# A change to a kernel

A Trainium2 kernel in Tile. Each change is traced through the code before it is run; then its result is given, and at the end why.

## The inputs

From the reference program:

~~~python
D_MODEL = 1024
BATCH = 1
SEQ = 256
DEPTH = 2
CTX_LEN = 256
GRID_W = 64
EPS = 1e-6
NEG = -1e30
LB_FLOOR = 1e-30
ML_HEADS = 4
ML_HD = 96
ML_W = ML_HEADS * ML_HD
ML_CHUNK = 64
M_INIT = -1e30
HG_HEADS = 4
HG_DV = 64
HG_DK = 128
HG_W = HG_HEADS * HG_DV
HG_FW = HG_HEADS * HG_DK
HG_CHUNK = 32
DA_HEADS = 4
DA_HD = 48
DA_VD = 2 * DA_HD
DA_W = DA_HEADS * DA_VD
Q_BLOCK = 128
ROPE_BASE = 10000.0
D_MIX = ML_W + HG_W + DA_W
D_FF = ((8 * D_MODEL + 3 * 256 - 1) // (3 * 256)) * 256
IN_SIZES = (ML_W, ML_W, ML_W, ML_W, 2 * ML_HEADS, 2 * ML_HEADS,
            HG_FW, 2 * HG_FW, HG_W, HG_W,
            2 * DA_HEADS * DA_HD, 2 * DA_HEADS * DA_HD, DA_W)
D_IN = sum(IN_SIZES)
kernel_name = 'hybrid_mlstm_hgrn2_diffattn_dit_block'
_drawn_inputs = setup_inputs
def setup_inputs(seed: int = 0) -> dict:
    key = jax.random.key(seed)
    ks = jax.random.split(key, 24)
    f32 = jnp.float32
    L = DEPTH
    D = D_MODEL
    def nrm(k, shape, s):
        return s * jax.random.normal(k, shape, f32)
    return {
        'x': nrm(ks[0], (BATCH, SEQ, D), 1.0),
        'c': nrm(ks[1], (BATCH, D), 1.0),
        'ctx': nrm(ks[2], (BATCH, CTX_LEN, D), 1.0),
        'c_ctx': nrm(ks[3], (D,), 1.0),
        'w_ada': nrm(ks[4], (L, D, 6 * D), 0.5 * D ** -0.5),
        'b_ada': nrm(ks[5], (L, 6 * D), 0.02),
        'g_pre_mix': 1.0 + nrm(ks[6], (L, D), 0.1),
        'g_post_mix': 1.0 + nrm(ks[7], (L, D), 0.1),
        'g_pre_ffn': 1.0 + nrm(ks[8], (L, D), 0.1),
        'g_post_ffn': 1.0 + nrm(ks[9], (L, D), 0.1),
        'w_in': nrm(ks[10], (L, D, D_IN), D ** -0.5),
        'b_in': nrm(ks[11], (L, D_IN), 0.02),
        'w_out': nrm(ks[12], (L, D_MIX, D), D_MIX ** -0.5),
        'ml_f_bias': jnp.linspace(3.0, 6.0, 2 * ML_HEADS, dtype=f32)[None] + nrm(ks[13], (L, 2 * ML_HEADS), 0.1),
        'ml_norm': 1.0 + nrm(ks[14], (L, ML_W), 0.1),
        'hg_lb': nrm(ks[15], (L, 2 * HG_FW), 1.0),
        'hg_norm': 1.0 + nrm(ks[16], (L, HG_W), 0.1),
        'da_lambda': nrm(ks[17], (L, 4, DA_HD), 0.1),
        'da_norm': 1.0 + nrm(ks[18], (L, DA_VD), 0.1),
        'w_ffn_gate': nrm(ks[19], (L, D, D_FF), D ** -0.5),
        'w_ffn_up': nrm(ks[20], (L, D, D_FF), D ** -0.5),
        'w_ffn_down': nrm(ks[21], (L, D_FF, D), D_FF ** -0.5),
    }
def setup_inputs(seed=0):
    import zlib
    import numpy as np
    out = dict(_drawn_inputs(seed))
    spreads = {}
    factors = {}
    for name, (base, spread) in spreads.items():
        noise = np.random.default_rng([zlib.crc32(name.encode()), seed]).standard_normal(out[name].shape)
        drawn = base * np.exp(spread * noise) if base else spread * noise
        out[name] = jnp.asarray(drawn.astype(out[name].dtype))
    for name, factor in factors.items():
        out[name] = (out[name] * factor).astype(out[name].dtype)
    return out
~~~

## The kernel

This version passes the check below. Parts that the changes do not touch are left out, as marked.

~~~python
import math
from contextlib import ExitStack
import numpy as np
import concourse.bass as bass
import concourse.tile as tile
from concourse import mybir
from concourse.masks import make_identity
from concourse._compat import with_exitstack
F32 = mybir.dt.float32
F32R = mybir.dt.float32r
U8 = mybir.dt.uint8
BF16 = mybir.dt.bfloat16
AF = mybir.ActivationFunctionType
ALU = mybir.AluOpType
AX = mybir.AxisListType
P = 128
D = 1024
KD = D // P
DEPTH = 2
EPS = 1e-6
NEG = -1e30
FLOOR = 1e-30
DFF = 2816
ML_H, ML_D = 4, 96
HG_H, HG_V = 4, 64
DA_H, DA_D, DA_V = 4, 48, 96
GRID_W = 64
O_MLQ, O_MLV, O_MLO, O_MLI = 0, 768, 1152, 1536
O_HGQ, O_HGF, O_HGV = 1552, 2064, 3088
O_DAQ, O_DAV = 3600, 4368
C_U, C_L, C_J, C_COS, C_SIN, C_N = 0, 128, 256, 384, 432, 480
LEVELS = (1, 2, 4, 8, 16, 32, 64)
SMALL = 5
def const_table():
# ... lines 35 to 40 left out
    row = np.repeat(np.arange(n // GRID_W), GRID_W).astype(np.float32)
    col = np.tile(np.arange(GRID_W), n // GRID_W).astype(np.float32)
# ... lines 43 to 49 left out
def mask_table():
    s, t = np.arange(P)[:, None], np.arange(P)[None, :]
    m = [((s % 32) // (2 * lv) == t // (2 * lv)) & ((s % 32) // lv != t // lv) for lv in LEVELS[:SMALL]]
    return np.concatenate([x[:, :32] for x in m], axis=1).astype(np.float32)
def vap(base, off, dims):
    return bass.AP(tensor=base.tensor, offset=base.offset + off,
                   ap=[list(base.ap[0])] + [list(d) for d in dims])
WSP = 2
PK = 7
NPT = 2
NMM = 4
HP1, AHEAD, CHAIN = 20, 2000, 4000
WARM = (7, 0, 10, 0, 2, 4, 6, 3)
NAH = 2
KPOOL = (0, 1, 0, 0, 0, 0, 0)
def lockstep(*gens):
    gens = list(gens)
    while gens:
        for g in list(gens):
            try:
                next(g)
            except StopIteration:
                gens.remove(g)
@with_exitstack
def dit_block(ctx: ExitStack, tc: tile.TileContext, x, c, ctx_in, c_ctx, w_ada, b_ada, g_pre_mix,
# ... lines 75 to 77 left out
    V, S, G, PE, SY = nc.vector, nc.scalar, nc.gpsimd, nc.tensor, nc.sync
    pool = lambda name, bufs=1, **kw: ctx.enter_context(tc.tile_pool(name=name, bufs=bufs, **kw))
# ... lines 80 to 84 left out
    wp = pool("wp")
    sm = pool("sm", 2)
    stg = pool("stg")
    psm = pool("psm", NMM, space=bass.MemoryType.PSUM)
# ... lines 89 to 93 left out
    def nm(s):
        uid[0] += 1
        return f"{s}_{uid[0]}"
    def pst(shape, mm=False):
        if mm:
            return psm.tile(shape, F32, tag="mm", name=nm("mm"))
        return psx.tile(shape, F32, tag="mx", name=nm("mx"))
    r128 = lambda a: a.rearrange("(k p) -> k p", p=P)
    early = ExitStack()
    ep = early.enter_context(tc.tile_pool(name="early", bufs=1, reuse_waits="tile"))
    rowA = ep.tile([40, P], F32, tag="rows", name="rowA")
    aw0 = ep.tile([P, KD, 2, P], F32, tag="aw", name=nm("aw"), bufs=4)
    def load_aw(aw, k, i):
        SY.dma_start(out=aw[:, :, i, :], in_=w_ada[0, :, i * D + k * P:i * D + (k + 1) * P].rearrange("(k p) n -> p k n", p=P))
# ... lines 108 to 112 left out
    R = [None] * 4
    def load_rows():
        for t in range(4):
            R[t] = res.tile([P, D], F32, tag=f"R{t}", name=nm("R"))
            SY.dma_start(out=R[t], in_=(ctx_in if t < 2 else x)[0, (t % 2) * P:(t % 2 + 1) * P, :])
    load_rows()
    ident = const.tile([P, P], F32, tag="ident", name="ident")
    make_identity(nc, ident)
    acc0 = [pst([P, 512], mm=i < NMM) for i in range(4)]
    def warm(n):
        for _ in range(n):
            PE.matmul(acc0[3][:, :P], lhsT=ident, rhs=ident, start=True, stop=True, skip_group_check=True)
    warm(WARM[0])
    with tc.high_priority(offset=AHEAD):
# ... lines 127 to 129 left out
        cc = const.tile([P, 40], F32, tag="cc", name="cc")
        V.tensor_copy(cc, prow[:, 0:40])
        sig = const.tile([P, 16], F32, tag="sig", name="sig")
        S.activation(sig, cc[:, 0:16], AF.Sigmoid)
        csil = const.tile([P, KD, 32], F32, tag="csil", name="csil")
# ... lines 135 to 137 left out
    esel = const.tile([P, 2, 32], F32, tag="esel", name="esel")
# ... lines 139 to 141 left out
    mhalf = const.tile([P, 16], F32, tag="mhalf", name="mhalf")
    V.memset(mhalf, -0.5)
    adaC, ggd = {}, {}
    ADA_COLS = ((0, D), (2 * D,), (3 * D, 4 * D), (5 * D,))
    def ada_group(l, g, place):
# ... lines 147 to 149 left out
        ba = par.tile([P, 512], F32, tag="ba", name=nm("ba"))
# ... lines 151 to 155 left out
        def load(i, k):
            raw = wp.tile([P, D], F32, tag="araw", name=nm("araw"), bufs=2)
            SY.dma_start(out=raw, in_=w_ada[l, k * P:(k + 1) * P, c01[i]:c01[i] + D])
            return raw
        raws = [load(*todo[0])]
        accs = {}
        for n_, (i, k) in enumerate(todo):
            if n_ + 1 < len(todo):
                raws.append(load(*todo[n_ + 1]))
            raw = raws.pop(0)
            if k == 0:
# ... lines 167 to 174 left out
        ps = psa.tile([P, 512], F32, tag="ada", name=nm("ada"))
        for r in kinds:
            for j in range(ns):
                PE.matmul(ps[32 * j:32 * j + 32, :], lhsT=esel[:, r, :], rhs=accs[j // 2][r][:, (j % 2) * 512:(j % 2 + 1) * 512],
                          start=r == 0, stop=r == kinds[-1], skip_group_check=True)
        V.tensor_add(ba[:32 * ns], ps[:32 * ns], ba[:32 * ns])
        if g % 2:
            gp = par.tile([64, 512], F32, tag="gp", name=nm("gp"))
# ... lines 183 to 186 left out
            gd = drp.tile([2, D], F32, tag=f"gd{l}{g}", name=nm("gd"))
# ... lines 188 to 190 left out
        else:
# ... lines 192 to 194 left out
            cm = par.tile([P, 4, 4, 2], F32, tag=f"adaC{g}", name=nm("adaC"))
# ... lines 196 to 200 left out
    def ada_step():
        pace[0] += 1
        if pending and pace[0] % pace[1] == 0:
            try:
                next(pending[0])
            except StopIteration:
                pending.pop(0)
                ada_step_now()
    def ada_step_now():
        if pending:
            try:
                next(pending[0])
            except StopIteration:
                pending.pop(0)
                ada_step_now()
    def ada_flush():
        while pending:
            ada_step_now()
    def wload(srcs, hold=None, eng=None):
        tot = sum(src.shape[1] for src in srcs)
        dims = [P, 4, 256] if tot <= 256 else [P, 2, 512]
        raw = wp.tile(dims, F32, tag="wraw", name=nm("wraw"), bufs=3)
        if hold is not None:
            hi, lo = hold
        else:
            hi = wp.tile(dims, F32R, tag="whi", name=nm("whi"), bufs=2)
            lo = wp.tile(dims, F32R, tag="wlo", name=nm("wlo"), bufs=2)
        n = 0
        for src in srcs:
            nk, w = src.shape[0] // P, src.shape[1]
            SY.dma_start(out=raw[:, :nk, n:n + w], in_=src.rearrange("(k p) n -> p k n", p=P))
            n += w
        with tc.high_priority(offset=AHEAD):
            S.copy(hi[:, :nk, :n], raw[:, :nk, :n])
            (eng or V).tensor_tensor(lo[:, :nk, :n], raw[:, :nk, :n], hi[:, :nk, :n], op=ALU.subtract)
        return hi, lo
    def mm(ps, lhs, rhs, first, last):
        PE.matmul(ps, lhsT=lhs, rhs=rhs, start=first, stop=last, skip_group_check=True)
    def upper(ps, blk, act, t, first):
        hi, _, ks = blk
        for kk, k in enumerate(ks):
            mm(ps, act(0, k, t), hi[:, kk], first and kk == 0, False)
            mm(ps, act(1, k, t), hi[:, kk], False, False)
    def lower(ps, blk, act, t, last):
        _, lo, ks = blk
        for kk, k in enumerate(ks):
            mm(ps, act(0, k, t), lo[:, kk], False, last and k == ks[-1])
    def blocks_of(srcs, holds=None):
        k0 = 0
        for si, pieces in enumerate(srcs):
            nk, n = pieces[0].shape[0] // P, sum(p.shape[-1] for p in pieces)
            hi, lo = wload(pieces, holds and holds[si])
            yield hi[:, :, :n], lo[:, :, :n], range(k0, k0 + nk)
            k0 += nk
    def gemm_tm(srcs, act, tiles, evac, pre=None):
        n = sum(p.shape[-1] for p in srcs[0])
        tiles = list(tiles)
        wide = n > 256
        bank = lambda t: t if wide else t // 2
        banks = {b: pst([P, 512] if wide else [P, 2, 256], mm=True) for b in sorted({bank(t) for t in tiles})}
        dst = lambda t: banks[t][:, :n] if wide else banks[bank(t)][:, t % 2, :n]
        new = lambda t: wide or t - 1 not in tiles or t % 2 == 0
        for si, blk in enumerate(blocks_of(srcs)):
# ... lines 264 to 266 left out
            if wide and end:
                for t in tiles:
                    upper(dst(t), blk, act, t, si == 0)
                    lower(dst(t), blk, act, t, True)
                    evac([t], dst(t))
            else:
# ... lines 273 to 281 left out
    def gemm_bt(cols, act, tiles, evac):
        blks = [list(blocks_of(srcs, holds)) for srcs, holds in cols]
        for t in tiles:
            for ci, bl in enumerate(blks):
                ps = pst([P, 512], mm=True)
                for blk in bl:
                    upper(ps, blk, act, t, blk is bl[0])
                for blk in bl:
                    lower(ps, blk, act, t, blk is bl[-1])
                evac(ci, t, ps)
    def gemm_cm(srcs, t0, t1, evac):
        n = srcs[0][0].shape[-1]
        banks = [pst([P, 512], mm=True) for _ in range(n // P)]
        k0 = 0
        for si, pieces in enumerate(srcs):
            nk = pieces[0].shape[0] // P
            hi, lo = wload(pieces)
            end = si == len(srcs) - 1
            for cb, b in enumerate(banks):
                for kk in range(nk):
                    w = hi[:, kk, cb * P:(cb + 1) * P]
                    mm(b[:, :t1 - t0], w, hT[0][:, k0 + kk, t0:t1], si == 0 and kk == 0, False)
                    mm(b[:, :t1 - t0], w, hT[1][:, k0 + kk, t0:t1], False, False)
            for cb, b in enumerate(banks):
                for kk in range(nk):
                    mm(b[:, :t1 - t0], lo[:, kk, cb * P:(cb + 1) * P], hT[0][:, k0 + kk, t0:t1], False, end and kk == nk - 1)
            k0 += nk
            ada_step()
        for cb, b in enumerate(banks):
            evac(cb, b[:, :t1 - t0])
    def w_src(w, c0, n):
        return [[w[kh * 512:(kh + 1) * 512, c0:c0 + n]] for kh in range(2)]
    def mod_cols(l, which):
        cm = adaC[l, 2 * which]
        gk = "gpm" if which == 0 else "gpf"
        gsrc = cols[:, pos[gk, l]:pos[gk, l] + 8]
        u = par.tile([P, 2, KD], F32, tag=f"u{which}", name=nm("u"))
        for r in range(2):
            V.scalar_tensor_tensor(
                out=u[:, r, :].rearrange("p (j c) -> p j c", j=2),
                in0=cm[:, :, 2:4, r].rearrange("p c j -> p j c"), scalar=1.0,
                in1=gsrc.rearrange("p (j c) -> p j c", j=2),
                op0=ALU.add, op1=ALU.mult)
        return (lambda r, k: u[:, r, k:k + 1]), (lambda r, k: cm[:, k % 4, k // 4, r:r + 1])
    def rstd(ss, n, width):
        o = sm.tile([P, 4], F32, tag="rstd", name=nm("rstd"), bufs=8)
        G.tensor_scalar(o[:, :width], ss, 1.0 / n, EPS, ALU.mult, ALU.add)
        G.tensor_tensor(o[:, :width], o[:, :width], mhalf[:, :width], op=ALU.pow)
        return o[:, :width]
    hT = [hp.tile([P, KD, 512], F32R, tag=f"hT{i}", name=f"hT{i}") for i in range(2)]
    hact = lambda i, k, t: hT[i][:, k, t * P:(t + 1) * P]
    def norm_rows(t, xn):
        ss = sm.tile([P, 1], F32, tag="ss", name=nm("ss"), bufs=4)
        S.activation(xn, R[t], AF.Square, accum_out=ss)
        rs = rstd(ss, D, 1)
        V.tensor_scalar_mul(xn, R[t], rs)
        return xn
    def norm_scr(p_, tag, bufs=1):
        a = p_.tile([P, 4, 768], F32, tag=tag, name=nm("nsc"), bufs=bufs)
        return vap(a, 0, [[D, 2], [1, D]]), vap(a, 2 * D, [[512, 2], [256, 2], [1, 256]])
    def norm_T(u, s, hf, scr, xs=None, ahead=True):
        r = 1 if hf == 0 else 0
        xn, hs = scr
# ... lines 345 to 352 left out
        for kp in range(KD // 2):
# ... lines 354 to 361 left out
            for kk in range(2):
                k = 2 * kp + kk
                src = pt[:, kk].rearrange("p a b -> p (a b)")
                if kk == 0:
                    S.activation(h[:, kk], src, AF.Identity, bias=s(r, k), scale=u(r, k))
                else:
                    V.tensor_scalar(h[:, kk], src, u(r, k), s(r, k), ALU.mult, ALU.add)
            sl = slice(hf * 256, hf * 256 + 256)
            S.copy(hT[0][:, 2 * kp:2 * kp + 2, sl], h)
            V.tensor_sub(hT[1][:, 2 * kp:2 * kp + 2, sl], h, hT[0][:, 2 * kp:2 * kp + 2, sl])
    def post_norm(t, Z, zss, out=None):
        s1 = sm.tile([P, 1], F32, tag="ss", name=nm("ss"), bufs=4)
        V.tensor_scalar(zss, zss, 1.0 / D, EPS, ALU.mult, ALU.add, accum_out=s1)
        rs = sm.tile([P, 1], F32, tag="rstd", name=nm("rstd"), bufs=8)
        G.tensor_tensor(rs, s1, mhalf[:, :1], op=ALU.pow)
        for c_ in (slice(0, D),) if out is None else (slice(0, D // 2), slice(D // 2, D)):
            V.scalar_tensor_tensor(out=R[t][:, c_], in0=Z[:, c_], scalar=rs, in1=R[t][:, c_], op0=ALU.mult, op1=ALU.add)
            if out is not None:
                SY.dma_start(out=out[0, (t - 2) * P:(t - 1) * P, c_], in_=R[t][:, c_])
    def gate_rows(l, which, r, p_):
        t = p_.tile([P, D], F32, tag=f"gg{r}", name=nm("gg"))
        G.dma_start(out=t, in_=ggd[l, which][r].partition_broadcast(P))
        return t
# ... lines 385 to 387 left out
    b1 = const.tile([P, KD], F32, tag="b1", name="b1")
    V.tensor_scalar_add(b1, cc[:, 32:40], 1.0)
    ars, w0s = {}, {}
    def first_mod(k):
        aw = aw0
        if k > 0:
            aw = ep.tile([P, KD, 2, P], F32, tag="aw", name=nm("aw"), bufs=4)
# ... lines 395 to 398 left out
        ps = psa.tile([P, 256], F32, tag="ada", name=nm("ada"))
        for i in range(2):
            for j in range(4):
                PE.matmul(ps[32 * j:32 * j + 32, :], lhsT=csil[:, 2 * j + i, :],
                          rhs=aw[:, 2 * j + i].rearrange("p a b -> p (a b)"), start=i == 0, stop=i == 1, skip_group_check=True)
        ars[k] = ep.tile([P, 2, P], F32, tag="ar", name=nm("ar"), bufs=2)
        with tc.high_priority(offset=AHEAD):
            V.tensor_copy(ars[k], ps.rearrange("p (a b) -> p a b", a=2))
    def first_norm(k):
# ... lines 408 to 412 left out
        us = ep.tile([P, 3, 2], F32, tag="us", name=nm("us"), bufs=4)
        V.reduce_sum(us[:, 0:2], vap(pt, 0, [[P, 2], [1, 2], [32, 4]]), axis=AX.X)
        V.tensor_scalar(us[:, 2], us[:, 1], b1[:, k:k + 1], cc[:, 16 + k:17 + k], ALU.add, ALU.mult)
        V.tensor_scalar_add(us[:, 0], us[:, 0], cc[:, 24 + k:25 + k])
# ... lines 417 to 421 left out
        h = ep.tile([P, 4, P], F32, tag="h0", name=nm("h0"), bufs=2)
        for r in (1, 0):
            src = pts[r].rearrange("p a b -> p (a b)")
            S.activation(hT[0][:, k, 256 - 256 * r:512 - 256 * r], src, AF.Identity, bias=us[:, 0, r:r + 1], scale=us[:, 2, r:r + 1])
            q = 1 - r
            V.tensor_scalar(h[:, 2 * r:2 * r + 2], pts[q], us[:, 2, q:q + 1], us[:, 0, q:q + 1], ALU.mult, ALU.add)
        V.tensor_sub(hT[1][:, k, :], h.rearrange("p a b -> p (a b)"), hT[0][:, k, :])
    def first_product(k):
        hi, lo = (w[:, k % 2, :N0] for w in w0s[k // 2])
        if k == 0:
            warm(WARM[7])
        for t in range(4):
            mm(acc0[t][:, :N0], hact(0, k, t), hi, k == 0, False)
            mm(acc0[t][:, :N0], hact(0, k, t), lo, False, False)
        for t in range(4):
            mm(acc0[t][:, :N0], hact(1, k, t), hi, False, k == KD - 1)
    for k in range(KD + 2):
        if k < KD:
            first_mod(k)
        if k == PK:
            b0_first = vap(stg.tile([P, 4, 768], F32, tag="qk", name=nm("b0")), 0, [[1, 512]])
# ... lines 443 to 446 left out
            rows = ep.tile([P, P], F32, tag="prow", name="rows")
# ... lines 448 to 455 left out
            ct = const.tile([P, C_N], F32, tag="ct", name="ct")
            SY.dma_start(out=ct, in_=ctab)
            lmask = const.tile([P, 32 * SMALL], U8, tag="lmask", name="lmask")
            lmf = ep.tile([P, 32 * SMALL], F32, tag="lmf", name="lmf")
            SY.dma_start(out=lmf, in_=mtab)
        if k == 0:
            xn = ep.tile([P, 4, D], F32, tag="xn", name="xn")
# ... lines 463 to 472 left out
    cols = const.tile([P, P], F32, tag="cols", name="cols")
    V.tensor_copy(cols, prow)
    col = lambda key, i=0: cols[:, pos[key] + i:pos[key] + i + 1]
    ones = const.tile([P, P], F32, tag="ones", name="ones")
    G.memset(ones, 1.0)
    ident2 = const.tile([P, 64], F32R, tag="ident2", name="ident2")
    V.tensor_tensor(ident2, ident[:, 0:64], ident[:, 64:128], op=ALU.add)
    Um, Lm, Jm = (ct[:, o:o + P] for o in (C_U, C_L, C_J))
    lbt = const.tile([P, 8, 8], F32, tag="lbt", name="lbt")
# ... lines 482 to 484 left out
    V.tensor_sub(lbt[:, 2], l1, lbt[:, 0])
    S.activation(lbt[:, 1:3], lbt[:, 1:3], AF.Exp)
    V.tensor_add(lbt[:, 3], lbt[:, 1], lbt[:, 2])
    V.reciprocal(lbt[:, 3], lbt[:, 3])
# ... lines 489 to 494 left out
    for l in range(DEPTH):
# ... lines 496 to 500 left out
        if full:
            turn = [0]
            def place0(kinds):
                turn[0] ^= 2
                return {r: res.tile([P, D], F32, tag=f"R{turn[0] + r}", name=nm("acc")) for r in kinds}
            pending += [ada_group(0, g, place0) for g in (1, 2)]
        mst = ExitStack()
        Y = {t: yp.tile([P, D], F32, tag=f"Y{t}", name=nm("Y")) for t in qt}
        mix = mst.enter_context(tc.tile_pool(name=f"mix{l}", bufs=1, reuse_waits="tile"))
        class Bias:
            def __init__(self, parts, p_=None):
                self.parts, self.row, self.pool = parts, None, p_
            def load(self):
                if self.row is None:
                    if self.pool is None:
                        self.row = mix.tile([P, 256], F32, tag="brow", name=nm("brow"), bufs=2)
                    else:
                        self.row = self.pool.tile([P, 512], F32, tag="brow", name=nm("brow"))
                    o = 0
                    for p in self.parts:
                        SY.dma_start(out=self.row[:, o:o + p.shape[-1]], in_=p.partition_broadcast(P))
                        o += p.shape[-1]
            def __getitem__(self, sl):
                return self.row[sl]
            def over(self, a, b, n):
                return self.row[:, a:b].unsqueeze(1).to_broadcast([P, n, b - a])
        def head_norm(src, tiles, d, y0, gain, act):
            n = len(tiles)
            sq = mix.tile([P, 4, ML_D], F32, tag="hsq", name=nm("hsq"), bufs=1)[:, :n, :d]
            ss = sm.tile([P, 4], F32, tag="hss", name=nm("hss"), bufs=4)
            if act:
                for i in range(n):
                    S.activation(sq[:, i], src[:, i], AF.Square, accum_out=ss[:, i:i + 1])
            else:
                V.tensor_mul(sq, src, src)
                V.reduce_sum(ss[:, :n], sq, axis=AX.X)
            rs = rstd(ss[:, :n], d, n)
            for i, t in enumerate(tiles):
                yv = Y[t][:, y0:y0 + d]
                V.scalar_tensor_tensor(out=yv, in0=src[:, i], scalar=rs[:, i:i + 1], in1=yv if gain is None else gain,
                                       op0=ALU.mult, op1=ALU.mult)
        Vda = mix.tile([P, 4, 384], F32, tag="Vda", name=nm("Vda"))
        Vml = mix.tile([P, 4, ML_H, ML_D + 1], F32, tag="Vml", name=nm("Vml"))
        G.memset(Vml[:, :, :, ML_D:ML_D + 1], 1.0)
        gt = mix.tile([P, 4, 16], F32, tag="gt", name=nm("gt"))
        Fs = mix.tile([P, 4, 2, 4], F32, tag="Fs", name=nm("Fs"))
        gpd = mix.tile([P, 4, 2, 32], F32, tag="gpd", name=nm("gpd"))
        Mr = mix.tile([64, 512], F32, tag="Mr", name=nm("Mr"))
        Mp = mix.tile([P, 512], F32R, tag="Mp", name=nm("Mp"))
        en = mix.tile([P, 4, 2, 4], F32, tag="en", name=nm("en"))
        hst = ExitStack()
        hg = hst.enter_context(tc.tile_pool(name=f"hg{l}", bufs=1, reuse_waits="tile"))
        Vhg = hg.tile([P, 4, 256], F32, tag="Vhg", name=nm("Vhg"))
# ... lines 554 to 556 left out
        def b0_load():
            if l > 0:
                b0.load()
            G.tensor_tensor(b0[:, 136:144], b0[:, 136:144], b0[:, 400:408], op=ALU.add)
        def ev_first(tt, ps):
            for dst, c0, n in ((Vda[:, tt[0], 256:384], 0, 128), (gt[:, tt[0], :], 128, 16), (Vhg[:, tt[0], :], 144, 256)):
                V.tensor_tensor(dst, ps[:, c0:c0 + n], b0[:, c0:c0 + n], op=ALU.add)
# ... lines 564 to 572 left out
        def ml_gates():
            lf = hg.tile([P, 4, 8], F32, tag="lf", name=nm("lf"))
            tmp = hg.tile([P, 4, 8], F32, tag="lft", name=nm("lft"))
            S.activation(tmp, gt[:, :, 8:16], AF.Abs)
            S.activation(tmp, tmp, AF.Exp, scale=-1.0)
            S.activation(tmp, tmp, AF.Ln, bias=1.0)
            V.tensor_scalar_min(lf, gt[:, :, 8:16], 0.0)
            V.tensor_sub(lf, lf, tmp)
            ls = hg.tile([P, 4, 8], F32, tag="ls", name=nm("ls"))
# ... lines 582 to 588 left out
            fp = pst([P, 4, 8])
            PE.matmul(fp, lhsT=ones, rhs=ls, start=True, stop=False, skip_group_check=True)
            for c0, tri in ((0, Um), (4, Lm)):
                PE.matmul(fp[:, :, c0:c0 + 4], lhsT=tri, rhs=lf[:, :, c0:c0 + 4], start=False, stop=True, skip_group_check=True)
            V.tensor_copy(Fs, fp[:, :, :].rearrange("p t (d h) -> p t d h", d=2))
            G.memset(gpd, 0.0)
            V.tensor_sub(gpd[:, :, :, 0:4], gt[:, :, 0:8].rearrange("p t (d h) -> p t d h", d=2), Fs)
            pr = pst([64, 4, P])
            for t in range(4):
                PE.matmul(pr[0:32, t, :], lhsT=gpd[:, t, 0, :], rhs=ident, start=True, stop=True)
            for n_, t in enumerate(order):
                PE.matmul(pr[32:64, n_, :], lhsT=gpd[:, t, 1, :], rhs=Jm, start=True, stop=True)
            cma = hg.tile([64, 512], F32, tag="cma", name=nm("cma"))
            cmb = hg.tile([64, 512], F32, tag="cmb", name=nm("cmb"))
# ... lines 603 to 612 left out
            V.tensor_tensor(en, vap(pmt, 0, [[64, 4], [32, 2], [1, 4]]), Fs, op=ALU.add)
            S.activation(en, en, AF.Exp, scale=-1.0)
        Ohg = hg.tile([P, 4, 256], F32, tag="Ohg", name=nm("Ohg"))
        Fh, Kh, Qh = {}, {}, {}
        nbf = const.tile([P, 8], F32, tag=f"nbf{l}", name=f"nbf{l}")
        G.tensor_scalar(nbf, cols[:, pos["bqf", l] + 4:pos["bqf", l] + 12], -1.0, 0.0, ALU.mult, ALU.add)
        def hg_proj(hpair):
            for dd in range(2):
                def ev_f(cb, ps, dd=dd):
                    h = 2 * hpair + cb
                    if dd == 0:
                        Fh[h] = hg.tile([P, 2, 512], F32, tag="Fh", name=nm("Fh"), bufs=2)
                        Kh[h] = hg.tile([P, 2, 512], F32, tag="Kh", name=nm("Kh"), bufs=2)
                    ch = dd * 4 + h
                    S.activation(Fh[h][:, dd], ps, AF.Sigmoid, bias=col(("bqf", l), 4 + ch))
                    S.activation(Kh[h][:, dd], ps, AF.Sigmoid, bias=nbf[:, ch:ch + 1], scale=-1.0)
                    if full:
                        G.tensor_scalar(Fh[h][:, dd], Fh[h][:, dd], 1.0, FLOOR, ALU.mult, ALU.add)
# ... lines 631 to 635 left out
            def ev_q(cb, ps):
                h = 2 * hpair + cb
                Qh[h] = hg.tile([P, 512], F32, tag="Qraw", name=nm("Qraw"), bufs=2)
                S.activation(Qh[h][:, q0:], ps, AF.Sigmoid, bias=col(("bqf", l), h))
                V.scalar_tensor_tensor(out=Qh[h][:, q0:], in0=ps, scalar=col(("bqf", l), h), in1=Qh[h][:, q0:],
                                       op0=ALU.add, op1=ALU.mult)
            gemm_cm(w_src(w_in[l], O_HGQ + hpair * 256, 256), q0, 512, ev_q)
        nt = len(qt)
        def hg_mix(h):
            F_, K_, q_ = Fh[h], Kh[h], Qh[h]
            Q = hg.tile([P, 2, 512], F32, tag="Qd", name=nm("Qd"), bufs=2)
            ks = hg.tile([P, 512], F32, tag="Ck", name=nm("ksum"), bufs=2)
            att = hg.tile([P, 4, P], F32, tag="att", name=nm("att"), bufs=2)
            V.tensor_tensor(ks[:, q0:], K_[:, 0, q0:], K_[:, 1, q0:], op=ALU.add)
            atd = hg.tile([P, 4, 32], F32, tag="atd", name=nm("atd"), bufs=2)
            pa = pst([P, 4, 32])
            for t in qt:
                for g in range(4):
                    c = slice(t * P + 32 * g, t * P + 32 * g + 32)
                    PE.matmul(pa[32 * g:32 * g + 32, t, :], lhsT=ks[:, c], rhs=q_[:, c], start=True, stop=True, skip_group_check=True)
            S.copy(atd[:, qt[0]:], pa[:, qt[0]:])
            for e in range(2):
                V.tensor_mul(Q[:, e, q0:], q_[:, q0:], F_[:, 1 - e, q0:])
            yield
            T = F_
            for li, m in enumerate(LEVELS):
                n = 512 // m
                C = hg.tile([P, 512], F32, tag="Ck", name=nm("Ck"), bufs=2)
                npair = 256 // m
                pq0 = q0 // (2 * m)
                np_ = npair - pq0
                S.copy(C[:, q0:].rearrange("p (a b i) -> p b a i", b=2, i=m),
                       vap(K_, 2 * m * pq0, [[512 + m, 2], [2 * m, np_], [1, m]]))
                w = 32 if li <= SMALL else 64
                ng, x = P // w, li >= SMALL
                pl = pst([P, 4, w])
                for t in qt:
                    for g in range(ng):
                        c = t * P + w * g
                        if x:
                            PE.matmul(pl[w * g:w * g + w, t, :], lhsT=C[:, c:c + w], rhs=Q[:, 1 - g % 2, c + w - 2 * w * (g % 2):][:, :w],
                                      start=True, stop=True, skip_group_check=True)
                        else:
                            PE.matmul(pl[w * g:w * g + w, t, :].rearrange("p (a b i) -> p a b i", b=2, i=m), lhsT=C[:, c:c + w],
                                      rhs=vap(Q, c, [[2 * m, w // (2 * m)], [512 + m, 2], [1, m]]), start=True, stop=True, skip_group_check=True)
                if x:
                    for g in range(ng):
                        c = w * (g ^ 1)
                        S.copy(att[w * g:w * g + w, qt[0]:, c:c + w], pl[w * g:w * g + w, qt[0]:])
                else:
                    V.copy_predicated(atd[:, qt[0]:], lmask[:, 32 * li:32 * li + 32].unsqueeze(1).to_broadcast([P, nt, 32]), pl[:, qt[0]:])
                if li == SMALL - 1:
                    for g in range(4):
                        c = slice(32 * g, 32 * g + 32)
                        S.copy(att[c, qt[0]:, c], atd[c, qt[0]:])
                (G if KPOOL[li] else V).tensor_tensor(vap(K_, 0, [[512 + m, 2], [2 * m, npair], [1, m]]),
                                vap(K_, 0, [[512 + m, 2], [2 * m, npair], [1, m]]),
# ... lines 693 to 696 left out
                T2 = hg.tile([P, 2, n // 2], F32, tag=f"T{li % 2}{h % 2}", name=nm("T"))
                V.tensor_tensor(T2, vap(T, 0, [[n, 2], [2, n // 2]]), vap(T, 1, [[n, 2], [2, n // 2]]), op=ALU.mult)
                T = T2
                yield
            odd = h % 2
            att2 = hg.tile([P, 512], F32, tag="Ck" if odd else "att2", name=nm("att2"), bufs=1 + odd).rearrange("p (a b) -> p a b", a=4)
            p2 = pst([P, 4, P])
            for t in qt:
                if t % 2 == 1:
                    lhs, rhs = K_[:, 0, (t - 1) * P:t * P], Q[:, 1, t * P:(t + 1) * P]
                else:
                    lhs, rhs = K_[:, 1, (t + 1) * P:(t + 2) * P], Q[:, 0, t * P:(t + 1) * P]
                PE.matmul(p2[:, t, :], lhsT=lhs, rhs=rhs, start=True, stop=True)
            S.copy(att2[:, qt[0]:], p2[:, qt[0]:])
            V.tensor_scalar_mul(Q[:, 1, 384:512], Q[:, 1, 384:512], T[:, 0, 2:3])
            V.tensor_scalar_mul(Q[:, 0, 256:384], Q[:, 0, 256:384], T[:, 1, 3:4])
# ... lines 713 to 715 left out
            att3 = hg.tile([P, 512], F32, tag="Ck" if odd else "att3", name=nm("att3"), bufs=1 + odd).rearrange("p (a b) -> p a b", a=2)
            p3 = pst([P, 2, 256])
            for s_ in range(2):
                PE.matmul(p3[:, s_, :], lhsT=K_[:, 0, s_ * P:(s_ + 1) * P], rhs=Q[:, 1, 256:512], start=True, stop=False)
                PE.matmul(p3[:, s_, :], lhsT=K_[:, 1, s_ * P:(s_ + 1) * P], rhs=Q[:, 0, 256:512], start=False, stop=True)
            S.copy(att3, p3)
            fin[h] = [(att[:, t, :], t, t) for t in qt] + [(att2[:, t, :], t ^ 1, t) for t in qt] + [(att3[:, s_, :], s_, 2) for s_ in range(2)]
        fin = {}
        def hg_out(h0):
            po = pst([P, 512])
            nb = len(fin[h0])
            for n_ in range(nb):
                for i in range(2):
                    a, s_, t = fin[h0 + i][n_]
                    PE.matmul(po[64 * i:64 * i + 64, t * P:t * P + a.shape[1]], lhsT=Vhg[:, s_, (h0 + i) * HG_V:(h0 + i + 1) * HG_V], rhs=a,
                              start=n_ == 0, stop=n_ == nb - 1, skip_group_check=True)
            oT = hg.tile([P, 2, 512], F32, tag="Qd", name=nm("oT"), bufs=2)[:, 0, :]
            S.copy(oT[:, q0:], po[:, q0:])
            pt = pst([P, 4, P])
            for t in qt:
                PE.transpose(pt[:, t, :], oT[:, t * P:(t + 1) * P], ident)
            S.copy(Ohg[:, qt[0]:, h0 * HG_V:(h0 + 2) * HG_V], pt[:, qt[0]:])
        hg_proj(0)
        ml_gates()
# ... lines 740 to 742 left out
        def ev_g(tt, ps):
            for i, t in enumerate(tt):
                g_ = Y[t][:, 384:640]
                V.tensor_add(g_, ps[:, i], bg[:, :])
                sg = hg.tile([P, 256], F32, tag="sgt", name=nm("sgt"), bufs=1)
                S.activation(sg, g_, AF.Sigmoid)
                V.tensor_mul(g_, g_, sg)
# ... lines 750 to 756 left out
        def add_bias(dst, w, nb, bb):
            return lambda tt, ps: V.tensor_tensor(dst[:, tt[0]:tt[-1] + 1, w:w + nb], ps[:, :, :nb],
                                                  bb.over(0, nb, len(tt)), op=ALU.add)
        qk = stg.tile([P, 4, 768], F32, tag="qk", name=nm("qk"))
# ... lines 761 to 766 left out
        mlw = wst.enter_context(tc.tile_pool(name=f"mlw{l}", bufs=1, reuse_waits="tile"))
        dst_ = ExitStack()
        da = dst_.enter_context(tc.tile_pool(name=f"da{l}", bufs=1, reuse_waits="tile"))
        lv = da.tile([P, 4, DA_D], F32, tag="lv", name=nm("lv"))
        G.dma_start(out=lv, in_=da_lambda[l].rearrange("a d -> (a d)").partition_broadcast(P))
        dgain = da.tile([P, DA_V], F32, tag="dgain", name=nm("dgain"))
        G.dma_start(out=dgain, in_=da_norm[l].partition_broadcast(P))
        G.tensor_scalar(dgain, dgain, 1.0 - lam_init, 0.0, ALU.mult, ALU.add)
        lp = da.tile([P, 2, DA_D], F32, tag="lp", name=nm("lp"))
        V.tensor_mul(lp, lv[:, 0::2, :], lv[:, 1::2, :])
        lm = da.tile([P, 4], F32, tag="lm", name=nm("lm"))
        V.reduce_sum(lm[:, 0:2], lp, axis=AX.X)
        S.activation(lm[:, 0:2], lm[:, 0:2], AF.Exp)
        V.tensor_sub(lm[:, 2:3], lm[:, 1:2], lm[:, 0:1])
        V.tensor_scalar_add(lm[:, 3:4], lm[:, 2:3], -lam_init)
        qkT = [da.tile([P, 4, 512], F32, tag=f"qkT{i}", name=nm("qkT")) for i in range(2)]
        for t in range(4):
            pad = da.tile([P, 16, 64], F32, tag="e", name=nm("pad"), bufs=2)
            G.memset(pad[:, :, DA_D:64], 0.0)
            u0_ = 0 if t in qt else 8
            if t < 2:
                G.tensor_scalar(pad[:, u0_:, 0:DA_D], qk[:, t, u0_ * DA_D:768].rearrange("p (u d) -> p u d", d=DA_D),
                                1.0, 0.0, ALU.mult, ALU.add)
            else:
                src = qk[:, t, :].rearrange("p (u a b e) -> p u a b e", u=16, a=2, b=2)
                dv = pad[:, :, 0:DA_D].rearrange("p u (a b e) -> p u a b e", a=2, b=2)
                tab = lambda o: ct[:, o + 24 * (t - 2):o + 24 * (t - 2) + 24].rearrange(
                    "p (a e) -> p a e", a=2).unsqueeze(1).to_broadcast([P, 16, 2, 12])
                cs, sn = tab(C_COS), tab(C_SIN)
                ra = da.tile([P, 16, 2, 12], F32, tag="ra", name=nm("ra"), bufs=1)
                x1, x2 = src[:, :, :, 0, :], src[:, :, :, 1, :]
                V.tensor_tensor(dv[:, :, :, 0, :], x1, cs, op=ALU.mult)
                V.tensor_tensor(ra, x2, sn, op=ALU.mult)
                V.tensor_tensor(dv[:, :, :, 0, :], dv[:, :, :, 0, :], ra, op=ALU.subtract)
                ra = da.tile([P, 16, 2, 12], F32, tag="ra", name=nm("ra"), bufs=1)
                V.tensor_tensor(dv[:, :, :, 1, :], x1, sn, op=ALU.mult)
                V.tensor_tensor(ra, x2, cs, op=ALU.mult)
                V.tensor_tensor(dv[:, :, :, 1, :], dv[:, :, :, 1, :], ra, op=ALU.add)
            for i in range(2):
                if i == 0 and t not in qt:
                    continue
                pt = pst([P, 4, P])
                for pr_ in range(4):
                    PE.transpose(pt[:, pr_, :], pad[:, i * 8 + 2 * pr_:i * 8 + 2 * pr_ + 2, :].rearrange("p u d -> p (u d)"), ident)
                S.copy(qkT[i][:, :, t * P:(t + 1) * P], pt)
        sc = DA_D ** -0.5
        def da_tile(t):
            nk = 512 if t >= 2 else 256
            n_ = nk // P
            for h in range(DA_H):
                mx = sm.tile([P, 8], F32, tag="damx", name=nm("damx"), bufs=4)
                pp = []
                for j in range(2):
                    ps = pst([P, 512])
                    PE.matmul(ps[:, :nk], lhsT=qkT[0][64 * j:64 * j + DA_D, h, t * P:(t + 1) * P],
                              rhs=qkT[1][64 * j:64 * j + DA_D, h, :nk], start=True, stop=True)
                    V.reduce_max(mx[:, j:j + 1], ps[:, :nk], axis=AX.X)
                    pp.append(ps)
                V.tensor_scalar_mul(mx[:, 2:4], mx[:, 0:2], -sc)
                e = da.tile([P, 2, 512], F32, tag="e", name=nm("e"), bufs=2)
                for j in range(2):
                    S.activation(e[:, j, :nk], pp[j][:, :nk], AF.Exp, bias=mx[:, 2 + j:3 + j], scale=sc, accum_out=mx[:, 4 + j:5 + j])
                yield
                V.reciprocal(mx[:, 6:8], mx[:, 4:6])
                V.tensor_mul(mx[:, 7:8], mx[:, 7:8], lm[:, 3:4])
                a = e[:, 0]
                V.tensor_scalar_mul(a[:, :nk], a[:, :nk], mx[:, 6:7])
                V.scalar_tensor_tensor(out=a[:, :nk], in0=e[:, 1, :nk], scalar=mx[:, 7:8], in1=a[:, :nk], op0=ALU.mult, op1=ALU.add)
                pt = pst([P, 4, P])
                for kt in range(n_):
                    PE.transpose(pt[:, kt, :], a[:, kt * P:(kt + 1) * P], ident)
                aT = da.tile([P, 4, P], F32, tag="aT", name=nm("aT"), bufs=2)
                S.copy(aT[:, :n_], pt[:, :n_])
                yield
                po = pst([P, DA_V])
                for kt in range(n_):
                    PE.matmul(po, lhsT=aT[:, kt, :], rhs=Vda[:, kt, h * DA_V:(h + 1) * DA_V],
                              start=kt == 0, stop=kt == n_ - 1)
                Oda = da.tile([P, 1, DA_V], F32, tag="Oda", name=nm("Oda"), bufs=2)
                S.copy(Oda[:, 0], po)
                head_norm(Oda, (t,), DA_V, 640 + h * DA_V, dgain, True)
                yield
        fwd = lambda s_, lo, hi: [(max(s_ * P, lo), hi)]
        rev = lambda s_, lo, hi: [(max(a, lo), min(b, hi)) for a, b in
                                  {0: [(0, 128), (256, 512)], 1: [(0, 512)], 2: [(256, 384)], 3: [(256, 512)]}[s_]]
        Ws = {}
        def ml_W(h, hf):
            lo, hi = hf * 256, hf * 256 + 256
            W = Ws[h, hf] = {}
            for d_ in range(2):
                c_ = 32 * d_ + h
                pm = pst([P, 256])
                PE.matmul(pm, lhsT=ident2[:, c_:c_ + 1].to_broadcast([P, P]), rhs=Mp[:, lo:hi], start=True, stop=True)
                for s_ in range(2 * hf + 2):
                    rng = [(a, b) for a, b in (rev if d_ else fwd)(s_, lo, hi) if b > a]
                    if not rng:
                        continue
                    a0 = min(a for a, _ in rng)
                    Dt = mlw.tile([P, max(b for _, b in rng) - a0], F32, tag=f"W{d_}{s_ if hf else ((0, 3), (2, 0))[d_][s_]}",
                                  name=nm("Dt"), bufs=ML_H)
                    W[d_, s_] = Dt, rng, a0
                    for a, b in rng:
                        S.activation(Dt[:, a - a0:b - a0], pm[:, a - lo:b - lo], AF.Exp, bias=gpd[:, s_, d_, h:h + 1], scale=-1.0)
                    a = s_ * P - a0
                    if s_ >= 2 * hf:
                        sgn = -1 if d_ else 1
                        G.affine_select(out=Dt[:, a:a + P], in_=Dt[:, a:a + P], pattern=[[sgn, P]], base=0,
                                        channel_multiplier=-sgn, compare_op=ALU.is_ge, fill=0.0)
                yield
        def chain(*gens):
            for g in gens:
                yield from g
        def spaced(gen, n):
            for _ in gen:
                for _ in range(n):
                    yield
        w_all = spaced(chain(*[ml_W(h, 1) for h in range(ML_H)]), WSP)
        if full:
            lockstep(chain(da_tile(2), da_tile(0)), chain(da_tile(3), da_tile(1)), w_all)
        else:
            lockstep(da_tile(2), da_tile(3), w_all)
        for i in range(3):
            bb = Bias([b_in[l, O_MLV + i * 256:O_MLV + (i + 1) * 256]])
            def ev_vo(tt, ps, i=i, bb=bb):
                c_ = 0
# ... lines 892 to 907 left out
        mqk = stg.tile([P, 4, 768], F32, tag="qk", name=nm("mqk"))
# ... lines 909 to 913 left out
        ggp = gst.enter_context(tc.tile_pool(name=f"gg{l}", bufs=1, side="right", reuse_waits="tile"))
        dst_ = ExitStack()
        ml = dst_.enter_context(tc.tile_pool(name=f"ml{l}", bufs=1, reuse_waits="tile"))
        mTs = {}
        def ml_T(h):
            mT = ml.tile([ML_D, 2, 512], F32, tag="mT", name=nm("mT"), bufs=4)
            mTs[h] = mT
            for i in range(2):
# ... lines 922 to 927 left out
                if i == 0:
                    S.copy(mT[:, 0, t0 * P:], src)
                else:
                    S.mul(mT[:, 1, :], src, ML_D ** -0.5)
        def ml_half(h, hf):
            mT = mTs[h]
            lo, hi = hf * 256, hf * 256 + 256
            W = Ws.pop((h, hf))
            for s_ in range(2 * hf + 2):
                pq = pst([P, 256], mm=hf == halves[0])
                PE.matmul(pq, lhsT=mT[:, 1, s_ * P:(s_ + 1) * P], rhs=mT[:, 0, lo:hi], start=True, stop=True)
                for d_ in range(2):
                    if (d_, s_) in W:
# ... lines 941 to 943 left out
            yield
            po = pst([P, 2, 2, ML_D + 1])
            for i, t in enumerate((2 * hf, 2 * hf + 1)):
                for d_ in range(2):
                    ss_ = [s_ for s_ in range(4) if (d_, s_) in W and any(a <= t * P < b for a, b in W[d_, s_][1])]
                    for n_, s_ in enumerate(ss_):
                        PE.matmul(po[:, i, d_, :], lhsT=W[d_, s_][0][:, t * P - W[d_, s_][2]:(t + 1) * P - W[d_, s_][2]], rhs=Vml[:, s_, h, :],
                                  start=n_ == 0, stop=n_ == len(ss_) - 1)
            rd = sm.tile([P, 2, 2], F32, tag="rd", name=nm("rd"), bufs=4)
            V.scalar_tensor_tensor(out=rd, in0=po[:, :, :, ML_D], scalar=-1.0, in1=en[:, 2 * hf:2 * hf + 2, :, h],
                                   op0=ALU.mult, op1=ALU.max)
            V.tensor_tensor(rd, rd, po[:, :, :, ML_D], op=ALU.max)
            V.reciprocal(rd, rd)
            Oml = ml.tile([P, 2, ML_D], F32, tag="Oml", name=nm("Oml"), bufs=4)
            for i in range(2):
                ov = Oml[:, i]
                S.activation(ov, po[:, i, 0, :ML_D], AF.Copy, scale=rd[:, i, 0:1])
                V.scalar_tensor_tensor(out=ov, in0=po[:, i, 1, :ML_D], scalar=rd[:, i, 1:2], in1=ov, op0=ALU.mult, op1=ALU.add)
            head_norm(Oml, (2 * hf, 2 * hf + 1), ML_D, h * ML_D, None, True)
            yield
        gcol = par.tile([P, KD], F32, tag="gcol", name=nm("gcol"))
# ... lines 965 to 967 left out
        def y_T(hf, kps):
            for kp in kps:
# ... lines 970 to 973 left out
                for kk in range(2):
                    k = 2 * kp + kk
                    src = pt[:, kk].rearrange("p a b -> p (a b)")
                    dh = hT[0][:, k, hf * 256:hf * 256 + 256]
                    S.activation(dh, src, AF.Copy, scale=gcol[:, k:k + 1])
                    V.scalar_tensor_tensor(out=hT[1][:, k, hf * 256:hf * 256 + 256], in0=src, scalar=gcol[:, k:k + 1],
                                           in1=dh, op0=ALU.mult, op1=ALU.subtract)
        Z, zss = {}, {}
        zbank = {}
        def out_mm(t, cb, w, k0, upper, first, last):
            ps = zbank[t, cb // 2][:, cb % 2]
            for kk in range(4):
                mm(ps, hact(0, k0 + kk, t), w[:, kk], first and cb % 2 == kk == 0, last and kk == 3)
                if upper:
                    mm(ps, hact(1, k0 + kk, t), w[:, kk], False, False)
        def ev_z(t, j):
            ps = zbank[t, j].rearrange("p a b -> p (a b)")
            cs_ = slice(j * 512, (j + 1) * 512)
            V.tensor_mul(Z[t][:, cs_], ps, gg1[0 if t >= 2 else 1][:, cs_])
            sq = sm.tile([P, 512], BF16, tag="sqz", name=nm("sqz"), bufs=1)
            S.activation(sq, ps, AF.Square, accum_out=zss[t][:, j:j + 1])
        def out_first(hf):
            tt_ = (2 * hf, 2 * hf + 1)
            for t in tt_:
                for j in range(2):
                    zbank[t, j] = pst([P, 2, 256], mm=True)
            for cb in range(4):
                hi, lo = wload([w_out[l, 512:1024, cb * 256:(cb + 1) * 256]])
                for t in tt_:
                    out_mm(t, cb, hi, 4, True, True, False)
                for t in tt_:
                    out_mm(t, cb, lo, 4, False, False, False)
        def out_rest(hf):
            tt_ = (2 * hf, 2 * hf + 1)
            for t in tt_:
                Z[t] = yp.tile([P, D], F32, tag=f"Y{t}", name=nm("Z"))
                zss[t] = sm.tile([P, 2], F32, tag=f"zss{t}", name=nm("zss"))
            ws = {}
            for cb in range(4):
                hi, lo = ws[cb] = wload([w_out[l, 0:512, cb * 256:(cb + 1) * 256]])
                if full or cb < 2:
                    for t in tt_:
                        out_mm(t, cb, hi, 0, True, False, False)
                    for t in tt_:
                        out_mm(t, cb, lo, 0, False, False, True)
                        if cb % 2:
                            ev_z(t, cb // 2)
# ... lines 1021 to 1052 left out
        if l + 1 < DEPTH:
            accq = stg.tile([P, 4, 768], F32, tag="qk", name=nm("accq"))
            turn1 = [0]
            def place1(kinds):
                turn1[0] ^= 1
                if turn1[0]:
                    return {r: vap(accq, D * r, [[1, D]]) for r in kinds}
                return {r: ff.tile([P, D], F32, tag="acc", name=nm("acc")) if r else vap(accq, 2 * D, [[1, D]]) for r in kinds}
            pending += [ada_group(l, 3, place1)] + [ada_group(l + 1, g, place1) for g in range(4)]
        with tc.tile_pool(name=f"ff{l}", bufs=1, reuse_waits="tile") as ff:
# ... lines 1063 to 1074 left out
            Z = {t: yp.tile([P, D], F32, tag=f"Y{t}", name=nm("Z")) for t in qt}
            zss = {t: sm.tile([P, 2], F32, tag=f"zss{t}", name=nm("zss")) for t in qt}
            groups = [(0, 8), (8, 8), (16, 6)]
            for gi, (c0, ncb) in enumerate(groups):
                GT = {}
                if gi == len(groups) - 1:
                    gg = {r: gate_rows(l, 1, r, ggp) for r in ((0, 1) if full else (0,))}
                alloc = lambda: [ff.tile([P, 2, 512], F32R, tag=f"GT{i}", name=nm("GT"), bufs=4) for i in range(2)]
# ... lines 1083 to 1085 left out
                for cp, a, b in blocks:
# ... lines 1087 to 1091 left out
                    def ev_gate(cb, ps):
                        sg = ff.tile([P, 512], F32, tag="sg", name=nm("sg"), bufs=3)
                        S.activation(sg[:, :n], ps, AF.Silu)
                        sgs[cb] = sg
                    def ev_up(cb, ps, cp=cp):
                        sg = sgs[cb]
                        V.tensor_mul(sg[:, :n], sg[:, :n], ps)
                        S.copy(GT[cp][0][:, cb, a:b], sg[:, :n])
                        V.tensor_sub(GT[cp][1][:, cb, a:b], sg[:, :n], GT[cp][0][:, cb, a:b])
                    gemm_cm(w_src(w_gate[l], cc_, 256), a, b, ev_gate)
# ... lines 1102 to 1107 left out
                def d_src(cb):
                    return [[w_down[l, (c0 + k) * P:(c0 + k + 2) * P, cb * 512:(cb + 1) * 512]] for k in range(0, ncb, 2)]
                def ev_d(t, ps, cb):
                    cs_ = slice(cb * 512, (cb + 1) * 512)
                    zs = Z[t][:, cs_]
                    if gi == 0:
                        V.tensor_copy(zs, ps)
                    else:
                        V.tensor_add(zs, zs, ps)
                    if last:
                        sq = sm.tile([P, 512], BF16, tag="sqz", name=nm("sqz"), bufs=1)
                        S.activation(sq, zs, AF.Square, accum_out=zss[t][:, cb:cb + 1])
                        (V if cb else G).tensor_tensor(zs, zs, gg[1 if t < 2 else 0][:, cs_], op=ALU.mult)
                for tt_ in ([(0, 1), (2, 3)] if last and full else [qt]):
                    for cb in range(2):
                        if last and cb:
                            hold = [ff.tile([P, 2, 512], F32R, tag=f"GT{i}", name=nm("wh"), bufs=4) for i in range(2)]
# ... lines 1125 to 1136 left out
                                def late_norm(u=u0, s=s0, scr=scr, xs=xs):
                                    with tc.high_priority(offset=CHAIN):
                                        norm_T(u, s, 1, scr, xs)
        gst.close()
_INS = ['x', 'c', 'ctx', 'c_ctx', 'w_ada', 'b_ada', 'g_pre_mix', 'g_post_mix', 'g_pre_ffn', 'g_post_ffn',
        'w_in', 'b_in', 'w_out', 'ml_f_bias', 'ml_norm', 'hg_lb', 'hg_norm', 'da_lambda', 'da_norm',
        'w_ffn_gate', 'w_ffn_up', 'w_ffn_down']
def kernel(**inputs):
# ... lines 1145 to 1150 left out
    for name, a in named:
        arrays[f"in_{name}_dram"] = a
        args.append(nc.dram_tensor(f"in_{name}_dram", a.shape, mybir.dt.from_np(a.dtype), kind="ExternalInput").ap())
    args.append(nc.dram_tensor("out_0_dram", (1, 256, D), F32, kind="ExternalOutput").ap())
# ... lines 1155 to 1159 left out
~~~

## The check

Each version is built for the chip and then run in the instruction-level simulator with its race detector on. The run must end, and the outputs must be finite and agree with the reference within bounds. A version can fail by a data race, a semaphore race, a deadlock, NaN or inf, wrong values, a read of memory that it has not written, or a refusal by the build. The simulator fills memory that was never written with NaN and refuses most reads of bytes that still belong to an earlier tile. Tile gives a tile its slot at its first write; tiles of one tag take their slots in the order in which the code first writes them, while other ready work may be reordered; a deadlock over slots is found when the kernel is built.

## Change 1, to the kernel above

~~~diff
--- before.py
+++ after.py
@@ -814,23 +814,24 @@
             nk = 512 if t >= 2 else 256
             n_ = nk // P
             for h in range(DA_H):
-                mx = sm.tile([P, 8], F32, tag="damx", name=nm("damx"), bufs=4)
-                pp = []
+                mx = sm.tile([P, 8], F32, tag="damx", name=nm("damx"), bufs=6)
+                pp = [pst([P, 512]) for _ in range(2)] if nk > 256 else [pst([P, 2, 256])]
+                pv = [pp[j][:, :] if nk > 256 else pp[0][:, j] for j in range(2)]
                 for j in range(2):
-                    ps = pst([P, 512])
-                    PE.matmul(ps[:, :nk], lhsT=qkT[0][64 * j:64 * j + DA_D, h, t * P:(t + 1) * P],
-                              rhs=qkT[1][64 * j:64 * j + DA_D, h, :nk], start=True, stop=True)
-                    V.reduce_max(mx[:, j:j + 1], ps[:, :nk], axis=AX.X)
-                    pp.append(ps)
+                    PE.matmul(pv[j], lhsT=qkT[0][64 * j:64 * j + DA_D, h, t * P:(t + 1) * P],
+                              rhs=qkT[1][64 * j:64 * j + DA_D, h, :nk], start=True, stop=True, skip_group_check=True)
+                    if nk > 256:
+                        V.reduce_max(mx[:, j:j + 1], pv[j], axis=AX.X)
+                if nk <= 256:
+                    V.reduce_max(mx[:, 0:2], pp[0], axis=AX.X)
                 V.tensor_scalar_mul(mx[:, 2:4], mx[:, 0:2], -sc)
                 e = da.tile([P, 2, 512], F32, tag="e", name=nm("e"), bufs=2)
                 for j in range(2):
-                    S.activation(e[:, j, :nk], pp[j][:, :nk], AF.Exp, bias=mx[:, 2 + j:3 + j], scale=sc, accum_out=mx[:, 4 + j:5 + j])
+                    S.activation(e[:, j, :nk], pv[j], AF.Exp, bias=mx[:, 2 + j:3 + j], scale=sc, accum_out=mx[:, 4 + j:5 + j])
                 yield
                 V.reciprocal(mx[:, 6:8], mx[:, 4:6])
-                V.tensor_mul(mx[:, 7:8], mx[:, 7:8], lm[:, 3:4])
+                V.scalar_tensor_tensor(out=mx[:, 7:8], in0=mx[:, 7:8], scalar=mx[:, 4:5], in1=lm[:, 3:4], op0=ALU.mult, op1=ALU.mult)
                 a = e[:, 0]
-                V.tensor_scalar_mul(a[:, :nk], a[:, :nk], mx[:, 6:7])
                 V.scalar_tensor_tensor(out=a[:, :nk], in0=e[:, 1, :nk], scalar=mx[:, 7:8], in1=a[:, :nk], op0=ALU.mult, op1=ALU.add)
                 pt = pst([P, 4, P])
                 for kt in range(n_):
@@ -843,7 +844,7 @@
                     PE.matmul(po, lhsT=aT[:, kt, :], rhs=Vda[:, kt, h * DA_V:(h + 1) * DA_V],
                               start=kt == 0, stop=kt == n_ - 1)
                 Oda = da.tile([P, 1, DA_V], F32, tag="Oda", name=nm("Oda"), bufs=2)
-                S.copy(Oda[:, 0], po)
+                S.activation(Oda[:, 0], po, AF.Copy, scale=mx[:, 6:7])
                 head_norm(Oda, (t,), DA_V, 640 + h * DA_V, dgain, True)
                 yield
         fwd = lambda s_, lo, hi: [(max(s_ * P, lo), hi)]
~~~

### Trace

1. The diff, hunk by hunk, all inside `da_tile`.
- Hunk 1a: tag `damx` in pool `sm` goes from `bufs=4` to `bufs=6`; shape `[P, 8]` fp32 is unchanged.
- Hunk 1b: for `nk = 512`, two `pst([P, 512])` tiles as before. For `nk = 256`, one `pst([P, 2, 256])` tile of tag `mx` in `psx`; `pv[j] = pp[0][:, j]`.
- Hunk 1c: the score matmuls write `pv[j]` and gain `skip_group_check=True`. For `nk = 256` one `reduce_max` over `pp[0]` fills `mx[:, 0:2]`.
- Hunk 1d: the Exp reads `pv[j]`. `mx[:, 7:8]` is formed by `scalar_tensor_tensor` with scalar `mx[:, 4:5]`. The scaling of `a` by `mx[:, 6:7]` is removed.
- Hunk 2: the copy of `po` becomes `S.activation(..., AF.Copy, scale=mx[:, 6:7])`.

2. Which trips take the new `nk = 256` path? The line `lockstep(chain(da_tile(2), da_tile(0)), chain(da_tile(3), da_tile(1)), w_all)` runs under `if full:`. The definition of `full` is left out. The printed lines `if full:` with `ada_group(0, g, place0)` tie it to layer 0. So t = 0 and t = 1 run there with `nk = 256`, `n_ = 2`, h = 0..3: eight trips. Tiles t = 2, 3 have `nk = 512` in both layers.

3. Algebra. Write s0 = `mx[:, 4]`, s1 = `mx[:, 5]` (the Exp accumulator outputs) and L = `lm[:, 3]`.
- Before: a = e0/s0 + e1·L/s1.
- After: `mx[:, 7]` = (1/s1 · s0) · L, and a' = e1·`mx[:, 7]` + e0 = s0·a.
- `po` = a'ᵀ-product with `Vda`; its partition is the query row of tile t, since `lhsT=aT[:, kt, :]` has query rows as columns. `mx[:, 6:7]` = 1/s0 is per query row too.
- `Oda` = `po`/s0 gives the earlier value.
- With the row maximum subtracted, 1 ≤ s0, s1 ≤ 512, so the ratio s0/s1 stays finite.

The arithmetic agrees up to rounding.

4. Operand legality.
- The new `scalar_tensor_tensor` has `in0`, `scalar`, `in1` all in SBUF, fp32, `[128, 1]`, starting at partition 0: the same quadrant.
- `reduce_max(mx[:, 0:2], pp[0], axis=AX.X)` reduces `[P, 2, 256]` over the innermost dim to `[P, 2]`, with one PSUM input.
- The ScalarE Copy reads PSUM with a `[128, 1]` SBUF scale pointer, which ACTIVATE accepts.
- `pp[0]` is 2 × 256 × 4 = 2048 bytes per partition, exactly one bank.

All four are legal forms.

5. Writers before readers. `mx[:, 4:5]` is written by the j = 0 Exp (`accum_out=mx[:, 4 + j:5 + j]`) before the first `yield`, and the new VectorE read comes after it. `mx[:, 6:7]` is written by `V.reciprocal(mx[:, 6:8], mx[:, 4:6])` and is not overwritten; only column 7 is updated in place. The removed `tensor_scalar_mul` was the first VectorE access to `e[:, 0]`. The remaining `scalar_tensor_tensor` reads `in1=a[:, :nk]` itself and carries its own dependency on the Exp write. No unwritten byte is read.

6. Slots of `damx`. `mx` now lives until the `Oda` activation in the third phase of the trip. Two `da_tile` streams run in lockstep, each holding one `mx`, or two when the next head starts before the last one drains: four at most, against six slots. Growth is 2 slots of 32 bytes per partition, 64 bytes. The SBUF total cannot be formed from the printed lines. No slot cycle arises: the `Oda` activation for head h needs `po`, which does not wait on any later `mx`.

7. PSUM slots, tag `mx`. For `nk = 512` both tiles are created before the matmuls, but a slot is given at first write, and the write order j = 0, j = 1 is unchanged. For `nk = 256` the demand falls from two banks to one. Slot pressure does not rise.

8. Written-bits in the shared bank (t = 0, h = 0). Matmul j = 0 writes columns 0..255 with `start=True, stop=True`. Matmul j = 1 writes columns 256..511, also with `start=True`. The second clears the bits of the whole bank but not the data, and nothing accumulates afterwards. Both halves keep their values; this suspicion closes on `start=True, stop=True`.

9. Row tiles in the shared bank. The operands are `lhsT=qkT[0][64 * j:64 * j + DA_D, h, ...]` and `rhs=qkT[1][64 * j:64 * j + DA_D, h, :nk]`.
- j = 0 contracts over partitions 0..47, j = 1 over partitions 64..111.
- The Trainium skill, "TensorE: Matmul & The Clock Gate", states that the row tile position follows the operands' start partition, and that matmuls in distinct row groups run concurrently, starting about 4 ns apart.
- So j = 0 is row tile 0 and j = 1 is row tile 64.
- Both outputs have M = 128 columns (`t * P:(t + 1) * P`), so both cover all four quadrants of the bank.

10. What separated them before? The old loop had `ps = pst([P, 512])` inside `for j`, so each row tile wrote its own live tile and its own bank. For `nk = 512` the list `[pst([P, 512]) for _ in range(2)]` keeps that. For `nk = 256`, `pv[0] = pp[0][:, 0]` and `pv[1] = pp[0][:, 1]` are bytes 0..1023 and 1024..2047 of one bank.

11. Does anything order the two writes? The old `V.reduce_max` on `ps` between them is now under `if nk > 256:`, so for t < 2 the two matmuls are adjacent on TensorE with no reader in between. They write disjoint bytes, and neither reads what the other writes, so there is no data dependency. Tile gives two TensorE instructions queue order only. Matmuls start and complete in program order, but across row tiles they overlap in time. The Trainium skill, "PSUM — Partial Sum Buffer", states that different row tiles must not access one bank at the same time, that software has to synchronise them, and that such writes into one bank × quadrant raise a collision. Here 256 columns per matmul are written. The conflict stands in all eight trips, first at t = 0, h = 0 in layer 0.

12. Other-engine accesses to that bank. The single `reduce_max` reads both halves and waits for both matmuls. Both Exp instructions need `bias=mx[:, 2 + j:3 + j]`, which derives from that reduction, so ScalarE reads start after VectorE's read ends. The next writer of the slot waits for the tile's release. These pairs are ordered.

13. Weighing. Algebra, operand forms, slots and written-bits all close. One fault remains: two unsynchronised TensorE writes from row tiles 0 and 64 into the one bank of `pst([P, 2, 256])`, present on every schedule. It is met in layer 0 at `da_tile(0)`, before any output is stored. The remaining doubt is whether the race detector flags TensorE against TensorE across row tiles; the values themselves would be right if it did not. The forecast is a failure as a PSUM bank conflict.

Verdict before the run: it fails with a data race (chance of passing: 17 in 100).

### Result

The version failed with a data race.

~~~text
PsumBankConflict: PSUM bank conflict (core 0): PE WRITE(mx_540_3219) and the earlier PE WRITE(mx_540_3219) both use PSUM bank 5, partitions 0-31, and nothing orders them: the earlier instruction is PE instruction #1941 and engine PE is only synchronized with PE instructions through #1912. PSUM collision: two Tensor Engine matmuls from different row tiles (stationary operands at SBUF partitions 0 and 64, tiling mode 64x128) write the same PSUM bank quadrant (partitions 0-127 and 0-127) without ordering. The PE array runs different row tiles of one tiling mode concurrently; on trn2 this is NRT error 1004 (PSUM_COLLISION) at 4 or more fp32 columns per matmul and silently wrong sums at 1-2 columns.
Prior Instruction I-3220 :  PE Matmult wait:S[Activation_49]>=236 out=[dt.float32@mx_540_3219_set:[[512, 128], [1, 256]]] in=[dt.float32@qkT_404_2791_set:[[2048, 48], [1, 256]], dt.float32@qkT_403_2790_set:[[2048, 48], [1, 128]]] start_tensor_calc=True stop_tensor_calc=True tile_size=(64, 128) tile_position=(0, 0) 
Current Instruction I-3221 :  PE Matmult out=[dt.float32@mx_540_3219_set+256:[[512, 128], [1, 256]]] in=[dt.float32@qkT_404_2791_set+131072:[[2048, 48], [1, 256]], dt.float32@qkT_403_2790_set+131072:[[2048, 48], [1, 128]]] start_tensor_calc=True stop_tensor_calc=True tile_size=(64, 128) tile_position=(64, 0)  update:S[PE_49]+=3
~~~

## Trying a fix

Steps 9 to 11 found this fault: I-3220 and I-3221, at row positions 0 and 64, write `mx_540_3219` in bank 5, and TensorE is synchronized only through #1912, before #1941. The repair gives each row tile its own PSUM tile, since queue order cannot separate them.

~~~diff
--- before.py
+++ after.py
@@ -816,13 +816,10 @@
             for h in range(DA_H):
                 mx = sm.tile([P, 8], F32, tag="damx", name=nm("damx"), bufs=6)
-                pp = [pst([P, 512]) for _ in range(2)] if nk > 256 else [pst([P, 2, 256])]
-                pv = [pp[j][:, :] if nk > 256 else pp[0][:, j] for j in range(2)]
+                pp = [pst([P, 512]) for _ in range(2)]
+                pv = [pp[j][:, :nk] for j in range(2)]
                 for j in range(2):
                     PE.matmul(pv[j], lhsT=qkT[0][64 * j:64 * j + DA_D, h, t * P:(t + 1) * P],
                               rhs=qkT[1][64 * j:64 * j + DA_D, h, :nk], start=True, stop=True, skip_group_check=True)
-                    if nk > 256:
-                        V.reduce_max(mx[:, j:j + 1], pv[j], axis=AX.X)
-                if nk <= 256:
-                    V.reduce_max(mx[:, 0:2], pp[0], axis=AX.X)
+                    V.reduce_max(mx[:, j:j + 1], pv[j], axis=AX.X)
                 V.tensor_scalar_mul(mx[:, 2:4], mx[:, 0:2], -sc)
                 e = da.tile([P, 2, 512], F32, tag="e", name=nm("e"), bufs=2)
~~~

Two live `pst([P, 512])` tiles occupy different banks, so row tiles 0 and 64 no longer meet, for either `nk`. Each bank has its own maximum, as in the passing version, and PSUM demand returns to two banks per trip. The deferred division by `mx[:, 4]` and the six `damx` slots stay; their algebra closes. What remains is rounding, or a fault in the later phases that the stop at `da_tile(0)` hid; both look unlikely. Chance of passing: 93 in 100.

The patched version passed the check.

The run confirms that separate banks close the conflict and that nothing after `da_tile(0)` fails; the patched version was not run on a chip. The patch cures the fault. It gives up the shared bank and the single `reduce_max` over both halves for `nk = 256`, but keeps the division by `mx[:, 4]` deferred to `Oda`, `bufs=6` and `skip_group_check=True`, none of which was run alone.

## Why change 1 failed

The deciding rule is in the Trainium skill, "PSUM — Partial Sum Buffer": different row tiles of one tiling mode must not write one bank × quadrant unsynchronised, and disjoint columns do not help. Before the change, `ps = pst([P, 512])` inside `for j` kept the two writes apart by giving each row tile its own bank. A chip would be harmed too: at 256 fp32 columns per matmul, that page gives error 1004.

The trace in hindsight. The forecast of a failure was right, and steps 9 to 11 decided it. Step 2 tied `full` to layer 0 although its definition is left out; the message does not name the layer, but it bears out step 11's t = 0, h = 0: the `qkT` operands carry no offset in I-3220 and `+131072` = 64 × 2048 in I-3221, a move of 64 partitions with nothing added for h or t. Step 6's "four at most" live `mx` was a guess about scheduling. The result settles step 13's doubt: the detector does flag TensorE against TensorE across row tiles. Step 13's remark that the values would otherwise be right was not tested, since the run stopped at the conflict; it could hold for the simulator at most, and it is no comfort on a chip, where such writes raise an error. The patched version keeps the rescaling of steps 3 to 5 and `bufs=6`, and both hold in the simulator.

To carry over. When a change packs two matmul outputs into one PSUM tile, compare the start partitions of their `lhsT` operands. If they fall in different row tiles of one tiling mode and write the same quadrants of one bank, each output needs its own bank, or the second matmul must be made to wait until the first has completed, even with disjoint columns.
